# A change to a kernel

A Trainium2 kernel in raw Bass. Each change is traced through the code before it is run; then its result is given, and at the end why.

## The inputs

From the reference program:

~~~python
D_MODEL = 2048
BATCH = 1
SEQ = 256
DEPTH = 1
N_BRANCH = 4
BRANCH_WIDTH = D_MODEL // 4
LRU_WIDTH = BRANCH_WIDTH
LRU_BLOCKS = 8
LRU_BLOCK_DIM = LRU_WIDTH // LRU_BLOCKS
LRU_CONV = 4
LRU_C = 8.0
POOL_WIDTH = BRANCH_WIDTH
POOL_WINDOWS = (2, 4, 8, 16)
POOL_GROUPS = 4
POOL_GROUP_DIM = POOL_WIDTH // POOL_GROUPS
SCONV_WIDTH = BRANCH_WIDTH
SCONV_K = 3
ATTN_HEADS = 8
HEAD_DIM = BRANCH_WIDTH // ATTN_HEADS
ATTN_WIDTH = ATTN_HEADS * HEAD_DIM
Q_BLOCK = 128
D_FF = 4 * D_MODEL
EPS = 1e-6
IN_SIZES = (LRU_WIDTH, POOL_WIDTH, 3 * SCONV_WIDTH, 3 * ATTN_WIDTH, ATTN_HEADS, N_BRANCH * D_MODEL)
N_IN = sum(IN_SIZES)
HEAD_DIM_2 = 64
A_HEADS = 8
A_WIDTH = A_HEADS * HEAD_DIM_2
DILATED_PAIRS = ((128, 1), (512, 4), (2048, 16))
B_WIDTH = 512
CONV_WIDTH = 31
C_Q_HEADS = 16
C_KV_HEADS = 2
C_WIDTH = C_Q_HEADS * HEAD_DIM_2
C_WINDOW = 128
MIX_WIDTH = A_WIDTH + B_WIDTH + C_WIDTH
IN_WIDTH = sum(IN_WIDTHS)
D_FF_2 = -(-(8 * D_MODEL) // (3 * 256)) * 256
BLOCK = 128
def setup_inputs(seed=0):
    out = dict(first_inputs(seed))
    for name, value in second_inputs(seed + 1).items():
        if name != "x":
            out[name + "_2"] = value
    return out
def setup_inputs(seed=0):
    import zlib
    import numpy as np
    out = dict(_drawn_inputs(seed))
    spreads = {}
    factors = {'lru_br': 8.0,
     'lru_bi': 8.0,
     'q_norm_g': 4.522,
     'k_norm_g': 4.631,
     'norm1_g_2': 8.0,
     'a_q_g_2': 8.0,
     'a_k_g_2': 8.0,
     'conv_b_2': 26.001,
     'conv_ln_g_2': 45.395,
     'conv_ln_b_2': 43.936,
     'c_q_g_2': 8.0,
     'c_k_g_2': 8.0,
     'c_sinks_2': 129.716,
     'norm2_g_2': 6.291}
    for name, (base, spread) in spreads.items():
        noise = np.random.default_rng([zlib.crc32(name.encode()), seed]).standard_normal(out[name].shape)
        drawn = base * np.exp(spread * noise) if base else spread * noise
        out[name] = __import__('jax').numpy.asarray(drawn.astype(out[name].dtype))
    for name, factor in factors.items():
        out[name] = (out[name] * factor).astype(out[name].dtype)
    return out
~~~

## The kernel

This version passes the check below. Parts that the changes do not touch are left out, as marked.

~~~python
from contextlib import ExitStack
import numpy as np
import concourse.bass as bass
from concourse import mybir
F32 = mybir.dt.float32
F32R = mybir.dt.float32r
I32 = mybir.dt.int32
ALU = mybir.AluOpType
ACT = mybir.ActivationFunctionType
AX = mybir.AxisListType
P = 128
T = 256
MT = T // P
D = 2048
KT = D // P
NW = 512
UK = 4
UN = KT // UK
# ... lines 19 to 24 stand in the diff
HEADS = 8
HD = 64
AUG = HD + 2
FF2 = 5632
EPS = 1e-6
# ... lines 30 to 33 left out
KB = 1024
# ... lines 35 to 39 left out
R_CONV, R_CONVB, R_BR, R_BI, R_LAM, R_PSCALE, R_SC = 0, 4, 5, 6, 7, 8, 9
# ... lines 41 to 57 left out
PAIR_UNITS = KT // 2
GATE_SEVEN, DOWN_SEVEN = (3, 5), (3, 5)
FIRST_SEVEN, QUARTERS = (3, 5), 3
BRANCH_SEVEN, LATER = (3, 5), 3
def readers_before(run, who):
    return READERS[:run].count(who)
def pair_blocks(pair):
    tile, heads = GROUPS[2 * pair]
    return [(h + odd, kt, odd, i * (tile + 1) + kt)
            for i, h in enumerate(heads) for kt in range(tile + 1) for odd in range(2)]
def build(nc, t, out):
    ctx = ExitStack()
# ... lines 70 to 76 stand in the diff
        raw = at("raw", 0, [P, RAW, UK, NW])
        whi = at("whi", 32, [P, SPL, UK, NW], F32R)
        wlo = at("wlo", 48, [P, SPL, UK, NW], F32R)
        opA_hi = at("opA_hi", 64, [P, KT, T], F32R)
        opA_lo = at("opA_lo", 80, [P, KT, T], F32R)
        opB = at("opB", 96, [P, KT, 2, T], F32R)
# ... lines 83 to 94 left out
        f_raw = at("f_raw", c0 + 5, [P, KT, HEADS])
        steps = at("steps", c0 + 8, [P, 16], I32)
        gain_col = at("gain_col", c0 + 8.125, [P, KT])
        f_both = at("f_both", c0 + 5.5, [P, KT, 2, HEADS], F32R)
# ... lines 99 to 101 left out
        c1 = c0 + 8.25
# ... lines 103 to 142 left out
        assert c2 <= room, (c2, room)
# ... lines 144 to 148 left out
        acc = ctx.enter_context(nc.psum_tensor("acc", [P, 2, MT, NW], F32))
        tp = ctx.enter_context(nc.psum_tensor("tp", [P, 2, NW], F32))
        sd = ctx.enter_context(nc.psum_tensor("sd", [P, 2, NW], F32))
# ... lines 152 to 172 left out
        assert c1 + 40.5 <= room, (c1, room)
# ... lines 174 to 179 left out
        probs2 = [at("probs2_a", 150, [P, NW]), at("probs2_b", 152, [P, NW]), at("probs2_c", 64, [P, NW]),
                  at("probs3_c", c1 + 18.5, [P, NW])]
        probsT2 = [at("probsT2_a", 154, [P, NW]), at("probsT2_b", c1 + 30.5, [P, NW])]
        gain2 = at("gain2", c1, [P, D])
        silu_gate = at("silu_gate", 156, [P, MT, NW])
# ... lines 185 to 190 stand in the diff
        a_lo = [at("ag_lo", 152, [P, 2, 4, P], F32R), at("ad_lo", c1 + 4, [P, 2, 4, P], F32R)]
        vw = at("vw", 168, [P, 2, NW])
        yz = at("yz", c1 + 36, [P, 2, NW])
        q_sums = [at("q_sum", 166, [P, NW]), at("q_sum2", 148, [P, NW]), at("q_sum3", c0 + 1.5, [P, NW])]
        rstd_neg = at("rstd_neg", 150, [P, MT])
        stat2 = lambda k: smalls2[:, k * 48:(k + 1) * 48].rearrange("p (s c) -> p s c", s=3)
        negmax2, rowsum2, rinv2, sink_e = [stat2(k) for k in range(4)]
        nsink = smalls2[:, 192:208]
        bn6 = smalls2[:, 208:220].rearrange("p (m c) -> p m c", m=MT)
        bn2 = smalls2[:, 220:224].rearrange("p (m c) -> p m c", m=MT)
        bn_var, bn_root, bn_inv = [smalls2[:, 224 + 2 * k:226 + 2 * k] for k in range(3)]
        landed = [sem(f"landed{s}") for s in range(RAW)]
# ... lines 203 to 208 stand in the diff
        op_hi = sem("op_hi")
        op_lo = sem("op_lo")
        staged = sem("staged")
        x_in = [sem(f"x_in{j}") for j in range(UN)]
        x_rest = [sem(f"x_rest{j}") for j in range(2)]
# ... lines 214 to 237 left out
        f_split, f_mm, f_tok, f_abs, f_exp, f_log, f_cum, cum_mm = [
            sem("f_" + n) for n in ("split", "mm", "tok", "abs", "exp", "log", "cum", "cumm")]
# ... lines 240 to 263 left out
        class Chain:
# ... lines 265 to 270 left out
            def need(self, n):
                self.eng.wait_ge(self.s, n)
# ... lines 273 to 281 left out
        w_dn = rows_of(t["w_mlp_down"][0])
# ... lines 283 to 286 left out
        def load_unit(eng, group, j, w, kt, col, cols=NW):
            if not (isinstance(group, int) and group == 0):
                eng.wait_ge(lo_split, group * (UN * HV) + (j - RAW + 1) * HV)
            src = w[:, kt:kt + UK, col:col + cols] if isinstance(col, int) else w[:, kt:kt + UK, bass.ds(col, cols)]
            eng.dma_start(raw[:, j, :, 0:cols], src).then_inc(landed[j], 16)
        def loads_before(group):
            gates_ = sum(min(max(group - p.unit // UN, 0), 2) for p in PAIRS0)
            return group + gates_ + min(max(group - G_HEAD2, 0), 2) + max(group - G_PAIR0, 0)
        def parts(group):
            n = UK // HV if group == 0 else UK
            return [slice(k, k + n) for k in range(0, UK, n)]
        def share(k):
            return (k.stop - k.start) * HV // UK
        def hi_unit(eng, group, j, cols=NW):
            for k in parts(group):
                hi_part(eng, group, j, k, cols)
        def hi_part(eng, group, j, k, cols=NW):
            if group == 0 and j < SPL:
                eng.wait_ge(landed[j] if k.start else w_begun[j], 16)
            elif k.start == 0:
                eng.wait_ge(landed[j], loads_before(group + 1) * 16)
                eng.wait_ge(units_used, group * UN + j - SPL + 1)
            eng.activation(whi[:, j % SPL, k, 0:cols], raw[:, j, k, 0:cols], ACT.Copy).then_inc(hi_split, share(k))
        def lo_unit(eng, group, j, cols=NW):
            for k in parts(group):
                lo_part(eng, group, j, k, cols)
        def lo_part(eng, group, j, k, cols=NW):
# ... lines 314 to 321 stand in the diff
                done = group * (UN * HV) + j * HV + k.stop * HV // UK
                tiles = range(k.start, k.stop)
                eng.wait_ge(hi_split, done)
                for i in tiles:
                    for m in range(MT):
                        eng.matmul(acc[:, pair, m, 0:cols], hi[:, kt + i, m * P:(m + 1) * P], whi[:, s, i, 0:cols],
                                   start=first and i == 0, stop=False)
                        eng.matmul(acc[:, pair, m, 0:cols], lo[:, kt + i, m * P:(m + 1) * P], whi[:, s, i, 0:cols],
                                   start=False, stop=False)
                if mid and k == slice(0, UK):
                    mid()
# ... lines 333 to 339 stand in the diff
            if c < MT:
                return acc[:, group % 2, c, :]
            return (sd, tp)[group % 2][:, c - MT, :]
        def up_products(eng, group, j):
            s = j % SPL
            for k in parts(group):
                done = group * (UN * HV) + j * HV + k.stop * HV // UK
                tiles = range(k.start, k.stop)
                eng.wait_ge(hi_split, done)
                for i in tiles:
                    for c in range(CT):
                        eng.matmul(up_bank(group, c), whi[:, s, i, c * P:(c + 1) * P],
                                   opB[:, UK * j + i, :, :].rearrange("p v t -> p (v t)"),
                                   start=j == 0 and i == 0, stop=False)
                eng.wait_ge(lo_split, done)
                for i in tiles:
                    for c in range(CT):
                        mm = eng.matmul(up_bank(group, c)[:, 0:T], wlo[:, s, i, c * P:(c + 1) * P],
                                        opB[:, UK * j + i, 0, :], start=False, stop=j == UN - 1 and i == UK - 1)
            mm.then_inc(units_used, 1)
        def pair_free(eng, run, i=0, runs_a=0, runs_d=0):
            if run < 2:
                return
            who = READERS[run - 2]
            count = readers_before(run - 1, who)
            step = runs_a if who == "A" else runs_d
            eng.wait_ge(read_act if who == "A" else read_dve, count * MT + (i * (step * MT) if step else 0))
        def turn(eng, src, before):
            for m in range(MT):
                if not (isinstance(before, int) and before == 0):
                    eng.wait_ge(op_lo, before + m - 1)
                for c in range(CT):
                    tr = eng.transpose(tp[:, m, c * P:(c + 1) * P], src(m, c), ident[:, :])
                tr.then_inc(turned, 1)
        def turned_hi(eng, before, hi, kt):
            for m in range(MT):
                eng.wait_ge(turned, turns(before) + m + 1)
                eng.activation(hi[:, kt:kt + CT, m * P:(m + 1) * P],
                               tp[:, m].rearrange("p (c t) -> p c t", c=CT), ACT.Copy).then_inc(op_hi, 1)
        def turned_lo(eng, before, hi, lo, kt):
            for m in range(MT):
                eng.wait_ge(op_hi, before + m + 1)
                eng.tensor_tensor(lo[:, kt:kt + CT, m * P:(m + 1) * P],
                                  tp[:, m].rearrange("p (c t) -> p c t", c=CT),
                                  hi[:, kt:kt + CT, m * P:(m + 1) * P].bitcast(F32),
                                  ALU.subtract).then_inc(op_lo, 1)
        G_GATE0, G_LOOP, G_OUT, G_UP0, G_DLOOP, G_DLAST = 8, 13, 28, 32, 36, 60
        R_GATE0, R_LOOP, R_OUT, R_UP0, R_DLOOP, R_DLAST = 8, 16, 40, 44, 48, 72
# ... lines 388 to 401 left out
        PAIRS = []
# ... lines 403 to 463 left out
        PRODUCTS = [(s, f) for s, x in TAPS.items() for f in range(2) for _ in range(x[f][1])]
        PRODUCTS = [(s, f, sum(g == f for _, g in PRODUCTS[:n])) for n, (s, f) in enumerate(PRODUCTS)]
        def adds_through(n):
            _, f, e = PRODUCTS[n]
            last = n if e else next(k for k in range(n, len(PRODUCTS)) if PRODUCTS[k][1:] == (f, 1))
# ... lines 469 to 513 left out
        def chunk(n, width=NW):
            return slice(n * width, (n + 1) * width) if isinstance(n, int) else bass.ds(n * width, width)
        @block.sync
        def _(sp):
# ... lines 518 to 542 left out
            def x_part(j, b, landing):
                cols = slice(j * NW + b * T, j * NW + (b + 1) * T)
                sp.dma_start(xres[:, :, cols], x_rows[:, :, cols]).then_inc(landing, 16)
# ... lines 546 to 571 left out
            for i in range(3):
                for p in PAIRS0[2 * i:2 * i + 2]:
                    for v in range(p.units):
                        u = p.unit + v
                        sp.wait_ge(lo_split, (u - RAW + 1) * HV)
                        to = raw[:, u % RAW].rearrange("p (a b) c -> p a b c", a=2)
                        for b in range(2):
                            sp.dma_start(to[:, :, b, :], gate_cols[:, 2 * v:2 * v + 2, 2 * p.chunk[1] + b, chunk(i + 1)]
                                         ).then_inc(landed[u % RAW], 16)
# ... lines 581 to 588 left out
            for i in range(QUARTERS):
                for p in PAIRS1[2 * i:2 * i + 2]:
                    for v in range(p.units):
                        u = p.unit + v
                        sp.wait_ge(lo_split, (u - RAW + 1) * HV)
                        sp.dma_start(raw[:, u % RAW].rearrange("p (a b) c -> p a (b c)", a=2),
                                     w_dn[:, i * KT + 2 * v:i * KT + 2 * v + 2, chunk(p.chunk[1], 2 * NW)]
                                     ).then_inc(landed[u % RAW], 16)
# ... lines 597 to 602 left out
            for r, col in enumerate(HEAD2):
                for j in range(UN):
                    if r < 2:
                        sp.wait_ge(lo_split, (G_HEAD2 + r) * (UN * HV) + (j - RAW + 1) * HV)
                        for v in range(2):
                            sp.dma_start(raw[:, j, :, v * T:(v + 1) * T],
                                         conv_cols[:, UK * j:UK * (j + 1), v, r]).then_inc(landed[j], 16)
# ... lines 610 to 613 left out
            for p in PAIRS:
                part, n = p.chunk
                first = part and CH2_FIRST + (part - 1) * CH2_LOOP
                for v in range(p.units):
                    u = p.unit + v
                    sp.wait_ge(lo_split, (u - RAW + 1) * HV)
                    to = raw[:, u % RAW].rearrange("p (a b) c -> p a b c", a=2)
                    for b in range(2):
# ... lines 622 to 625 left out
                        sp.dma_start(to[:, :, b, :], src).then_inc(landed[u % RAW], 16)
# ... lines 627 to 635 left out
        def _(pool):
# ... lines 637 to 645 left out
            pool.affine_select(out=tri[:, :], in_=tri[:, :], compare_op=ALU.is_ge, fill=0.0, base=0,
                               pattern=[[1, P]], channel_multiplier=-1).then_inc(consts, 1)
            own.need(n2)
            pool.affine_select(out=mask[:, P:T], in_=mask[:, P:T], compare_op=ALU.is_ge, fill=NEG, base=0,
# ... lines 650 to 657 left out
            pool.iota(steps[:, :], pattern=[[1, 16]], base=1, channel_multiplier=0).then_inc(pads, 1)
# ... lines 659 to 661 left out
            for g in range(CT):
                src, dst, width = xpT[:, g, :], pool_a, 1
                while width < 2 << g:
                    lo = 2 * width - 1
                    own.done(pool.tensor_tensor(dst[:, lo:], src[:, lo:], src[:, lo - width:PP + T - width], ALU.add))
                    src, dst, width = dst[:, :], (pool_b if dst is pool_a else pool_a), 2 * width
# ... lines 668 to 686 left out
            pool.tensor_tensor(lru_z[:, :, :], lru_z[:, :, :], gbT[:, :, :], ALU.mult).then_inc(sc_gated, 1)
            pool.wait_ge(head_sum, 1)
            head_squares(1)
            def gained(run, n, gain=gainB):
                pool.wait_ge(read_dve, readers_before(run + 1, "D") * MT)
# ... lines 692 to 697 stand in the diff
            pool.iota(dist[:, 0, :], pattern=[[-1, P]], base=NW, channel_multiplier=1).then_inc(masks_raw, 1)
            pool.iota(dist[:, 1, :], pattern=[[-1, P]], base=NW, channel_multiplier=1).then_inc(masks_raw, 1)
            own.need(n0)
            pool.affine_select(out=win_mask[:, 0:P], in_=win_mask[:, 0:P], compare_op=ALU.is_ge, fill=NEG, base=-1,
                               pattern=[[1, P]], channel_multiplier=-1).then_inc(masks_ready, 1)
            pool.affine_select(out=win_mask[:, P:T], in_=win_mask[:, P:T], compare_op=ALU.is_ge, fill=NEG, base=0,
                               pattern=[[-1, P]], channel_multiplier=1).then_inc(masks_ready, 1)
            pool.wait_ge(mults_ready, 2)
            pool.affine_select(out=dil_mask[:, P:T], in_=near[:, :], compare_op=ALU.is_ge, fill=NEG, base=0,
                               pattern=[[-1, P]], channel_multiplier=1).then_inc(masks_ready, 1)
            pool.wait_ge(masks_ready, 3)
            pool.affine_select(out=near[:, :], in_=near[:, :], compare_op=ALU.is_ge, fill=0.0, base=0,
                               pattern=[[1, P]], channel_multiplier=-1).then_inc(masks_ready, 1)
            pool.affine_select(out=far[:, :], in_=far[:, :], compare_op=ALU.is_ge, fill=0.0, base=-1,
# ... lines 712 to 714 left out
            pool.wait_ge(units_used, G_HEAD2 * UN)
            pool.memset(kw[:, :, :, :], 0.0).then_inc(k_zero, 1)
            pool.wait_ge(units_used, (G_HEAD2 + len(HEAD2)) * UN)
# ... lines 718 to 724 left out
        def _(act):
            def evac(run, out, func=ACT.Copy, done=None, cols=NW):
                act.wait_ge(units_used, UN * (run + 1) if done is None else done)
                for m in range(MT):
                    act.activation(out(m), acc[:, run % 2, m, 0:cols], func, scale=rstd[:, m:m + 1]).then_inc(read_act, 1)
            def hidden_copy(run, group):
                act.wait_ge(units_used, group * UN)
                if run:
                    act.wait_ge(hidden_ready, run * 2)
                pair = (group - 1) % 2
                for h, banks in enumerate((acc[:, pair], (sd, tp)[pair])):
                    act.activation(hid_low[:, 2 * h:2 * h + 2, :], banks[:, :, T:2 * T], ACT.Copy).then_inc(hidden_low, 1)
            def hidden_hi(run, c):
                for h in range(2):
                    act.wait_ge(hidden_ready, run * 2 + h + 1)
                    act.activation(opA_hi[:, c * CT + 2 * h:c * CT + 2 * h + 2, :], hidT[:, 2 * h:2 * h + 2, :],
                                   ACT.Copy).then_inc(op_hi, 1)
            def seven_high(p, v):
                u, n = p.unit + v, sevens_before(p, v)
                act.wait_ge(landed[u % RAW], loads_before(u // UN + 1) * 16)
                if last_seven(p, v):
                    act.wait_ge(units_used, last_seven(p, v))
                act.activation(seven_hi[:, 0, :], raw[:, u % RAW, 0, :], ACT.Copy)
                act.activation(seven_hi[:, 1:3, :], raw[:, u % RAW, 2:4, :], ACT.Copy).then_inc(hi_split, 1)
# ... lines 749 to 751 left out
                act.activation(seven_hi[:, 5:7, :], p.t_sum[:, 2:4, :], ACT.Copy).then_inc(hi_split, 1)
            def sums_high(op, x, n):
                act.wait_ge(a_made, n + 1)
                act.activation(a_hi[op][:, x, :, :], a_sums[n >= SUMS0][:, :, :], ACT.Copy).then_inc(a_high, 1)
# ... lines 756 to 758 left out
            def q_copy(p):
                act.wait_ge(units_used, p.unit + p.seven[-1] + 1)
# ... lines 761 to 764 left out
                elif p.n:
                    last = (PAIRS1 if p.kind == "scaled" else PAIRS)[p.n - 1]
                    act.wait_ge(*((bank_read, 4 * last.n + 1) if last.kind == "gate" else (combined, last.combined + 4)))
                act.activation(p.q_sum[:, :], sd[:, 0, :], ACT.Copy).then_inc(q_copied, 1)
            def side_copy(n, out):
                act.wait_ge(side_turned, n + 1)
                rows = out.shape[0]
                act.activation(out, tp[0:rows, n % 2].rearrange("p (c t) -> p c t", c=CT), ACT.Copy).then_inc(side_read, 1)
# ... lines 773 to 788 left out
            def exps(a, g):
                tile, heads = GROUPS[g]
                width = (tile + 1) * P
                act.wait_ge(max_ready, a.first + g + 1)
                if a.first + g >= 3:
                    act.wait_ge(p_turned, a.first + g - 2)
# ... lines 795 to 798 left out
                if a.sinks:
                    c = first_column(g)
                    e = a.sinks[1][:, c:c + len(heads)]
                    act.wait_ge(sink_arg, a.first - len(GROUPS) + g + 1)
                    act.activation(e, e, ACT.Exp).then_inc(sink_exp, 1)
            def copy_probsT(a, g):
                act.wait_ge(p_turned, a.first + g + 1)
                if a.first + g >= 2:
                    act.wait_ge(pv_done, (a.first + g) // 2)
                act.activation(a.probsT[g % 2][:, :], sd[:, 1, :], ACT.Copy).then_inc(pT_ready, 1)
            def mixed_hi(a, tile, hi, kt, done):
                act.wait_ge(pv_done, pairs_before(a, tile))
                act.activation(hi[:, kt:kt + CT, tile * P:(tile + 1) * P],
                               a.out(tile).rearrange("p (c t) -> p c t", c=CT), ACT.Copy).then_inc(done, 1)
# ... lines 813 to 824 left out
            def first_hi(j, b):
                act.wait_ge(turned, T_XN + j * MT + b + 1)
                for c in range(2):
                    k = j * CT + 2 * b + c
                    ins = act.activation(opA_hi[:, k, :], tp[:, b, c * T:(c + 1) * T], ACT.Copy,
                                         scale=gain_col[:, k:k + 1])
                ins.then_inc(op_hi, 1)
            act.dma_start(gain_rows[0:KT, :], t["norm_mix_g"][0].rearrange("(k p) -> k p", p=P)).then_inc(gain_landed, 16)
            act.wait_ge(gain_turned, 1)
            act.activation(gain_col[:, :], sd[:, 0, 0:KT], ACT.Copy).then_inc(gain_ready, 1)
# ... lines 835 to 848 left out
            def side(s):
                if s == 3:
                    act.wait_ge(f_in, 16)
                    act.activation(f_hi, f_raw[:, :, :], ACT.Copy).then_inc(f_split, 1)
                if s == 4:
# ... lines 854 to 856 left out
                    act.activation(par[:, :, :], sd[:, 0, 0:CT * NPAR].rearrange("p (c r) -> p c r", c=CT),
                                   ACT.Copy).then_inc(par_ready, 1)
                if s == 5:
                    act.wait_ge(f_mm, 1)
                    act.activation(f_heads[0:2 * HEADS, :], sd[0:2 * HEADS, 1, 0:T], ACT.Copy).then_inc(f_rows, 1)
                if s == 6:
                    act.wait_ge(f_mm, 2)
                    for m in range(MT):
                        act.activation(ftok[:, m * HEADS:(m + 1) * HEADS], sd[:, 1, T + m * HEADS:T + (m + 1) * HEADS],
                                       ACT.Copy, scale=rstd[:, m:m + 1]).then_inc(f_tok, 1)
                    channel_copy(0, xaT, LP)
                if s == 8:
                    evac(1, lambda m: stage[:, m, :])
                    act.wait_ge(f_abs, 1)
                    act.activation(sp_e[:, :], sp_abs[:, :], ACT.Exp, scale=-1.0).then_inc(f_exp, 1)
                    act.wait_ge(lam_abs, 1)
                    act.activation(l_e[:, :], l_abs[:, :], ACT.Exp, scale=-1.0).then_inc(lam_exp, 1)
# ... lines 874 to 887 left out
                if s == 17:
                    act.wait_ge(z_ready, CT)
                    for c in range(CT):
                        act.activation(lru_r[:, c, :], lru_r[:, c, :], ACT.Exp, scale=l_c[:, c:c + 1]).then_inc(a_ready, 1)
# ... lines 892 to 901 left out
                if s == 25:
                    act.wait_ge(h_ready, CT)
                    act.activation(opB_hi[:, 0:CT, :], lru_u[:, :, :], ACT.Copy).then_inc(y_hi, 1)
                if s == 26:
                    head_root_of(0)
                    act.wait_ge(pool_mm, 1)
                    for c in range(CT):
                        act.activation(opB_hi[:, CT + c, :], sd[:, c // 2, (c % 2) * T:(c % 2 + 1) * T], ACT.Copy,
                                       scale=par[:, c, R_PSCALE:R_PSCALE + 1]).then_inc(y_hi, 1)
# ... lines 911 to 915 left out
                if s == 31:
                    act.wait_ge(sc_gated, 1)
                    act.activation(opB_hi[:, 2 * CT:3 * CT, :], lru_z[:, :, :], ACT.Copy).then_inc(y_hi, 1)
# ... lines 919 to 945 left out
            def sigmoids(p):
                for b in range(2):
                    for m in range(MT):
                        act.wait_ge(gate_summed, 4 * p.n + 2 * b + m + 1)
                        act.activation(gates[:, 2 * p.chunk[1] + b, m, :], acc[:, b, m, :], ACT.Sigmoid,
                                       scale=rstd[:, m:m + 1]).then_inc(read_act, 1)
            def merged_hi(c):
# ... lines 953 to 955 left out
                if c == 0:
                    act.wait_ge(lo_split, (PAIRS0[-1].unit + BRANCH_SEVEN[-1] + 1) * HV)
# ... lines 958 to 1003 left out
            for i in range(QUARTERS):
# ... lines 1005 to 1016 left out
                for c in range(UN):
                    g = i * 2 * UN + G_DLOOP + UN + c
                    for j in range(UN):
                        hi_unit(act, g, j)
                        if c and j == 0:
                            hidden_copy((i + 1) * UN + c - 1, g)
                        if c and j == 1:
# ... lines 1024 to 1032 stand in the diff
                        hidden_hi(4 * UN - 1, 3)
                    if n == 0 and j == 2:
                        act.wait_ge(combined, 6 * len(PAIRS1))
                        act.wait_ge(staged, 4 * MT)
                        act.dma_start(gainB[:, :], t["norm1_g_2"][0].partition_broadcast(P)).then_inc(gain_in[1], 16)
                    if n and j == 0:
                        act.wait_ge(read_dve, readers_before(R_DLAST + n, "D") * MT)
# ... lines 1040 to 1042 left out
            def evac2(r, out, func=ACT.Copy):
                evac(R_HEAD2 + r, out, func, (G_HEAD2 + r + 1) * UN, head2_cols(HEAD2[r]))
            def tp_copy(name, out, scale=1.0):
                b, n = tp_use(name)
                act.wait_ge(tp_full[b], n + 1)
                act.activation(out, tp[:, b].rearrange("p (c t) -> p c t", c=CT), ACT.Copy,
                               scale=scale).then_inc(tp_free[b], 1)
# ... lines 1050 to 1052 left out
            def keys_copy(name, out, norm):
# ... lines 1054 to 1056 left out
                for e in range(2):
# ... lines 1058 to 1061 left out
                    ins = act.activation(dst, src, ACT.Copy, scale=head_gain(norm)[rows])
                ins.then_inc(tp_free[b], 1)
            def head2_squares(n):
                run, src, _, width = NORMS2[n]
                act.wait_ge(read_act, readers_before(R_HEAD2 + run + 1, "A") * MT)
# ... lines 1067 to 1069 left out
            def conv_products(s):
                for n, (step, f, e) in enumerate(PRODUCTS):
                    if step == s:
# ... lines 1073 to 1077 left out
                        for c in range(2):
                            act.activation(tap_ring[:, n % RING, c, :], hT[:, 2 * f + c, k:k + T], ACT.Copy,
                                           scale=par[:, 2 * f + c, R_CONV2 + k:R_CONV2 + k + 1]).then_inc(tap_made, 1)
            def conv_inputs(f):
                act.wait_ge(units_used, (G_HEAD2 + f + 1) * UN)
                for m in range(MT):
                    act.activation(u_sb[:, m, :], acc[:, (R_HEAD2 + f) % 2, m, 0:T], ACT.Copy, scale=rstd[:, m:m + 1])
                    act.activation(sig_sb[:, m, :], acc[:, (R_HEAD2 + f) % 2, m, T:2 * T], ACT.Sigmoid,
                                   scale=rstd[:, m:m + 1]).then_inc(read_act, 1)
# ... lines 1087 to 1089 left out
            def side2(s):
# ... lines 1091 to 1096 left out
                if s in (6, 10):
# ... lines 1098 to 1100 left out
                    act.activation(hT[:, 2 * f:2 * f + 2, CP:CP + T], tp[:, b].rearrange("p (c t) -> p c t", t=T),
                                   ACT.Copy).then_inc(tp_free[b], 1)
# ... lines 1103 to 1119 left out
                if s == CONF_STEP:
                    b, n = tp_use("n1")
                    act.wait_ge(tp_free[b], n + 1)
                    for c in range(CT):
                        act.activation(silT[:, c, :], silT[:, c, :], ACT.Silu, bias=par[:, c, R_LNB:R_LNB + 1],
                                       scale=par[:, c, R_LNG:R_LNG + 1]).then_inc(silu_done, 1)
                    act.wait_ge(silu_done, CT)
                if s == CONF_STEP:
                    act.activation(opA_hi[:, K_CONV:K_CONV + CT, :], silT[:, :, :], ACT.Copy).then_inc(conf_hi, 1)
# ... lines 1129 to 1168 left out
            def silu_gates(p):
# ... lines 1170 to 1172 left out
                for m in range(MT):
                    act.wait_ge(bank_read, 4 * p.n + m + 1)
                    act.activation(silu_gate[:, m, :], acc[:, 0, m, :], ACT.Silu, scale=rstd[:, m:m + 1]).then_inc(silu_in, 1)
            for p in PAIRS:
                for v in range(p.units):
# ... lines 1178 to 1185 left out
                    if v == 2 and p.n and PAIRS[p.n - 1].kind == "gate":
                        turned_hi(act, T_HID2 + (p.turned - 1) * MT, opA_hi, PAIRS[p.n - 1].chunk[1] * CT)
                    if (p.n, v - 1) in A_SUMS:
                        k, _, x = A_SUMS[p.n, v - 1]
                        sums_high(k, x, SUMS1 + list(A_SUMS).index((p.n, v - 1)))
                    if p.n == 0 and v == UN:
                        act.wait_ge(rstd_done, 4)
                        act.activation(q_sums[2][:, 0:MT], rstd[:, :], ACT.Silu)
                    if v == p.units - 1:
# ... lines 1195 to 1204 stand in the diff
            def side_turn(n, blocks):
                if n < 2:
                    pe.wait_ge(op_lo, T_YD)
                else:
                    pe.wait_ge(side_read, n - 1)
# ... lines 1210 to 1219 left out
            def lru_products(w):
                for c in range(CT):
                    mm = pe.matmul(sd[:, c // 2, (c % 2) * T:(c % 2 + 1) * T], w[:, c, :], lru_u[:, c, :],
                                   start=True, stop=True)
                mm.then_inc(lru_mm, 1)
            def qk(a, g):
                tile, heads = GROUPS[g]
                width = (tile + 1) * P
                if a.first + g:
                    pe.wait_ge(s_ready, a.first + g)
                for i, h in enumerate(heads):
                    mm = pe.matmul(sd[:, 0, i * width:(i + 1) * width], a.q(h)[:, tile * P:(tile + 1) * P],
                                   a.k(h)[:, 0:width], start=True, stop=True)
                mm.then_inc(qk_done, 1)
            def turn_probs(a, g):
                pe.wait_ge(p_scaled, a.first + g + 1)
                if a.first + g:
                    pe.wait_ge(pT_ready, a.first + g)
# ... lines 1238 to 1240 left out
            def pv(a, pair):
                tile = GROUPS[2 * pair][0]
                pe.wait_ge(pT_ready, a.first + 2 * pair + 2)
                for h, kt, odd, b in pair_blocks(pair):
                    o = a.out(tile)[odd * HD:(odd + 1) * HD, h // 2 * P:(h // 2 + 1) * P]
                    mm = pe.matmul(o, a.v(h, kt), a.probsT[odd][:, b * P:(b + 1) * P], start=kt == 0, stop=kt == tile)
                mm.then_inc(pv_done, 1)
# ... lines 1248 to 1261 left out
            def side(s):
# ... lines 1263 to 1269 left out
                if s == 3:
                    pe.wait_ge(f_split, 2)
                    for kt in range(KT):
                        pe.matmul(sd[0:2 * HEADS, 1, 0:T], f_both[:, kt, :, :].rearrange("p v h -> p (v h)"), opA_hi[:, kt, :],
                                  start=kt == 0, stop=False)
                        mm = pe.matmul(sd[0:HEADS, 1, 0:T], f_hi[:, kt, :], opA_lo[:, kt, :], start=False, stop=kt == KT - 1)
                    mm.then_inc(f_mm, 1)
# ... lines 1277 to 1307 left out
                if s == 24:
                    pe.wait_ge(pooled, CT)
                    pe.wait_ge(g_ready, CT)
                    for c in range(CT):
                        mm = pe.matmul(sd[:, c // 2, (c % 2) * T:(c % 2 + 1) * T], pw_sb[:, c, :],
                                       xpT[:, c, PP:], start=True, stop=True)
                    mm.then_inc(pool_mm, 1)
# ... lines 1315 to 1337 left out
            def mid(s):
# ... lines 1339 to 1348 left out
            pe.transpose(sd[:, 0, 0:KT], gain_rows[0:KT, :], ident[0:KT, 0:KT]).then_inc(gain_turned, 1)
# ... lines 1350 to 1384 left out
            def plain_products(p, v, hi, lo):
                u = p.unit + v
                s, first, last = u % SPL, v == 0, v == p.units - 1
                pe.wait_ge(hi_split, (u + 1) * HV)
# ... lines 1389 to 1392 left out
                def low(b, m, a):
# ... lines 1394 to 1396 left out
                if first or last:
                    for b, m in banks:
# ... lines 1399 to 1402 left out
                        pe.wait_ge(lo_split, (u + 1) * HV)
                        for a in range(2):
                            mm = low(b, m, a)
                        if last and (b, m) != banks[-1]:
                            mm.then_inc(bank_done, 1)
                else:
# ... lines 1409 to 1411 left out
                    pe.wait_ge(lo_split, (u + 1) * HV)
                    for a in range(2):
                        for b, m in banks:
                            mm = low(b, m, a)
                mm.then_inc(units_used, 1)
            def seven_products(p, v, hi, lo):
                u = p.unit + v
                first, last, x = v == p.seven[0], v == p.seven[-1], p.places.index(v)
# ... lines 1420 to 1435 left out
                for done, products in ((1, own), (2, made)):
                    pe.wait_ge(hi_split, u * HV + done)
# ... lines 1438 to 1440 left out
                    pe.wait_ge(lo_split, u * HV + done)
                    for bank, (a_h, a_l), i, alone in products:
                        mm = pe.matmul(bank, a_h, seven_lo[:, i, :], start=False, stop=alone and last)
                mm.then_inc(units_used, 1)
# ... lines 1445 to 1447 left out
            def gate_turn(i, last=False):
                for p in PAIRS0[2 * i:2 * i + 2]:
                    for v in range(p.units):
                        (seven_products if v in p.seven else plain_products)(p, v, opA_hi, opA_lo)
                for k in range(NB):
                    pair_free(pe, R_LOOP + NB + k, i, NB, NB)
                    unit_products(pe, G_LOOP + NB + i * 5, k, k % 2, opB_hi, opB_lo, CT * k, True, True)
                    if last and k < NB - 1:
# ... lines 1456 to 1458 left out
            gate_turn(2, last=True)
            for n in range(UN):
                for j in range(UN):
                    if n == 0:
                        xn_ready(j, T_MERGED)
                    products(G_OUT + n, R_OUT + n, j, opA_hi, opA_lo, UK * j)
# ... lines 1465 to 1477 left out
            for i in range(QUARTERS):
                for p in PAIRS1[2 * i:2 * i + 2]:
                    for v in range(p.units):
                        if p.chunk[1] == 0 and v % 2 == 0:
                            pe.wait_ge(op_lo, i * (UN * MT) + T_HID + (v // 2 + 1) * MT)
                        (seven_products if v in p.seven else plain_products)(p, v, opA_hi, opA_lo)
# ... lines 1484 to 1488 left out
                        if c == 0 and j == 0:
                            pe.wait_ge(combined, p.combined + 3)
                            pe.wait_ge(q_copied, p.order + 1)
                        up_products(pe, i * (2 * UN) + G_DLOOP + r, j)
            for n in range(UN):
# ... lines 1494 to 1500 stand in the diff
                b, n = tp_use(name)
                if n:
                    pe.wait_ge(tp_free[b], n)
                for c, x in enumerate(blocks):
                    tr = pe.transpose(tp[:, b, c * P:(c + 1) * P], x, ident[:, :])
# ... lines 1506 to 1564 left out
            for u, (kt, n, first, last) in enumerate(OUT2):
                run = out2_run(u)
# ... lines 1567 to 1572 left out
                unit_products(pe, G_OUT2 + u // UN, u % UN, run % 2, opA_hi, opA_lo, kt, first, last,
                              mid=lambda: mid2(8 * UN + u))
                side2(8 * UN + u)
            for p in PAIRS:
                hi, lo = (opB_hi, opB_lo) if p.op == 0 else (opA_hi, opA_lo)
# ... lines 1578 to 1589 left out
        def _(dve):
# ... lines 1591 to 1650 left out
            def score_step(a, g):
                tile, heads = GROUPS[g]
                width, n, c = (tile + 1) * P, len(heads), first_column(g)
                dve.wait_ge(qk_done, a.first + g + 1)
                if a.first + g:
                    dve.wait_ge(p_ready, a.cols + c)
# ... lines 1657 to 1659 left out
                dve.wait_ge(s_ready, a.first + g + 1)
# ... lines 1661 to 1668 left out
                dve.wait_ge(max_ready, a.first + g + 1)
                dve.tensor_tensor(a.sinks[1][:, c:c + n], a.negmax[:, c:c + n], floor, ALU.subtract).then_inc(sink_arg, 1)
            def scale_probs(a, g):
                tile, heads = GROUPS[g]
                width, n, c = (tile + 1) * P, len(heads), first_column(g)
                cols = slice(c, c + n)
                dve.wait_ge(p_ready, a.cols + c + n)
                if a.sinks:
                    dve.wait_ge(sink_exp, a.first - len(GROUPS) + g + 1)
# ... lines 1678 to 1682 left out
            def mixed_lo(a, tile, hi, lo, kt):
# ... lines 1684 to 1688 left out
                dve.tensor_tensor(lo[:, k, tokens], a.out(tile).rearrange("p (c t) -> p c t", c=CT),
                                  hi[:, k, tokens].bitcast(F32), ALU.subtract).then_inc(
# ... lines 1691 to 1704 left out
            def side(s):
# ... lines 1706 to 1762 left out
                if s == 16:
                    dve.wait_ge(units_used, 16)
# ... lines 1765 to 1809 left out
            def branch_part(n, k, run, done, i=0):
                dve.wait_ge(units_used, done)
# ... lines 1812 to 1824 left out
            def gained(norm, run, n):
# ... lines 1826 to 1829 left out
                for m in range(MT):
                    dve.wait_ge(read_dve, readers_before(run, "D") * MT + m + 1)
                    dve.tensor_tensor(stage[:, m, :], xres[:, m, chunk(n)], gainB[:, chunk(n)], ALU.mult).then_inc(staged, 1)
            def seven_low(p, v):
                u, n = p.unit + v, sevens_before(p, v)
                w = raw[:, u % RAW]
                dve.wait_ge(landed[u % RAW], loads_before(u // UN + 1) * 16)
                if last_seven(p, v):
                    dve.wait_ge(lo_split, last_seven(p, v) * HV)
# ... lines 1839 to 1845 left out
                if last_seven(p, v):
                    dve.wait_ge(units_used, last_seven(p, v))
                dve.wait_ge(hi_split, u * HV + 1)
                dve.tensor_tensor(seven_lo[:, 0, :], w[:, 0, :], seven_hi[:, 0, :].bitcast(F32), ALU.subtract)
                dve.tensor_tensor(seven_lo[:, 1:3, :], w[:, 2:4, :], seven_hi[:, 1:3, :].bitcast(F32),
                                  ALU.subtract).then_inc(lo_split, 1)
                dve.wait_ge(hi_split, u * HV + 2)
                dve.wait_ge(t_made, 3 * n + 3)
                dve.tensor_tensor(seven_lo[:, 3:7, :], p.t_sum[:, :, :], seven_hi[:, 3:7, :].bitcast(F32),
                                  ALU.subtract).then_inc(lo_split, 1)
            def operand_sums(op, unit, n, free):
                hi, lo = ((opB_hi, opB_lo), (opA_hi, opA_lo))[op]
                kt = slice(2 * unit, 2 * unit + 2)
                if free:
                    dve.wait_ge(units_used, free)
                a_full, a_sum = a_fulls[n >= SUMS0], a_sums[n >= SUMS0]
                if SUM_LOWS[n]:
                    dve.wait_ge(lo_split, SUM_LOWS[n] * HV)
# ... lines 1864 to 1887 left out
            def combine(p):
                dve.wait_ge(units_used, p.unit + p.seven[-1] + 1)
# ... lines 1890 to 1902 left out
            def bank_wait(p, b, m):
                if b and m:
                    dve.wait_ge(units_used, p.unit + p.units)
                else:
                    dve.wait_ge(bank_done, 3 * p.order + 2 * b + m + 1)
            def bank_to_x(p, b, m):
                x = xres[:, m, chunk(2 * p.chunk[1] + b)]
                bank_wait(p, b, m)
                if p.kind == "scaled":
                    dve.scalar_tensor_tensor(x, acc[:, b, m, :], rstd_sq[:, m:m + 1], x, ALU.mult, ALU.add).then_inc(read_dve, 1)
                else:
                    dve.tensor_tensor(x, acc[:, b, m, :], x, ALU.add).then_inc(bank_read, 1)
# ... lines 1915 to 2004 left out
            def hidden_squares(run, group):
                pair = (group - 1) % 2
                for h, banks in enumerate((acc[:, pair], (sd, tp)[pair])):
                    dve.wait_ge(hidden_low, run * 2 + h + 1)
                    dve.tensor_tensor(hidT[:, 2 * h:2 * h + 2, :], banks[:, :, 0:T], hid_low[:, 2 * h:2 * h + 2, :],
                                      ALU.add).then_inc(read_dve, 1)
                for h in range(2):
                    x = hidT[:, 2 * h:2 * h + 2, :]
                    dve.wait_ge(read_dve, (readers_before(R_UP0 + run_of(run), "D")) * MT + h + 1)
# ... lines 2014 to 2016 left out
            def hidden_lo(run, c):
                for h in range(2):
                    dve.wait_ge(op_hi, T_HID + run * MT + h + 1)
# ... lines 2020 to 2022 left out
            def add_scaled(run, n, done):
                dve.wait_ge(units_used, done)
# ... lines 2025 to 2027 left out
            def add_to_x(run, n, done):
                dve.wait_ge(units_used, done)
# ... lines 2030 to 2064 left out
            for i in range(QUARTERS):
                for p in PAIRS1[2 * i:2 * i + 2]:
                    for v in range(p.units):
# ... lines 2068 to 2071 left out
                        else:
                            lo_unit(dve, (p.unit + v) // UN, v % UN)
# ... lines 2074 to 2084 left out
                for c in range(UN):
                    g = i * 2 * UN + G_DLOOP + UN + c
                    for j in range(UN):
                        if c == 0 and j == 0:
                            banks_to_x(PAIRS1[2 * i + 1], lambda b, m: b == 0)
                        lo_unit(dve, g, j)
# ... lines 2091 to 2095 left out
                        if c and j == 0:
                            hidden_squares((i + 1) * UN + c - 1, g)
                        if c and j == 1:
                            hidden_lo((i + 1) * UN + c - 1, c - 1)
                        if c == UN - 1 and i + 1 < QUARTERS:
# ... lines 2101 to 2107 stand in the diff
                        hidden_lo(4 * UN - 1, 3)
                    if n and j == 0:
                        add_scaled(R_DLAST + n - 1, n - 1, (G_DLAST + n) * UN)
                        gained(1, R_DLAST + n - 1, n - 1)
                    if n and j == 2:
# ... lines 2113 to 2131 left out
            def product_add(n):
# ... lines 2133 to 2137 left out
                if e == 1:
                    first = next(k for k, x in enumerate(PRODUCTS) if x[1:] == (f, 0))
                    before = tap_ring[:, first % RING]
# ... lines 2141 to 2154 left out
            def side2(s):
# ... lines 2156 to 2221 left out
                if s == CONF_STEP:
                    dve.wait_ge(conf_hi, 1)
                    dve.tensor_tensor(opA_lo[:, K_CONV:K_CONV + CT, :], silT[:, :, :],
                                      opA_hi[:, K_CONV:K_CONV + CT, :].bitcast(F32), ALU.subtract).then_inc(conf_lo, 1)
# ... lines 2226 to 2238 left out
            def finish_first(p):
                if p.kind == "down":
                    bank_to_x(p, 0, 0)
                else:
                    bank_wait(p, 0, 0)
                    dve.tensor_tensor(acc[:, 0, 0, :], acc[:, 0, 0, :], p.q_sum[:, :], ALU.add).then_inc(bank_read, 1)
            def finish(p):
# ... lines 2246 to 2251 left out
                dve.tensor_tensor(acc[:, 0, 1, :], acc[:, 0, 1, :], vw[:, 1, :], ALU.subtract).then_inc(bank_read, 1)
                dve.wait_ge(combined, p.combined + 3)
                for m in range(MT):
                    bank_wait(p, 1, m)
                    dve.tensor_tensor(stage[:, m, :], acc[:, 1, m, :], yz[:, m, :], ALU.add).then_inc(bank_read, 1)
# ... lines 2257 to 2260 left out
            for p in PAIRS:
                for v in range(p.units):
# ... lines 2263 to 2266 left out
                    else:
                        lo_unit(dve, (p.unit + v) // UN, (p.unit + v) % UN)
# ... lines 2269 to 2275 left out
                    if v == 2 and p.n and PAIRS[p.n - 1].kind == "gate":
                        turned_lo(dve, T_HID2 + (p.turned - 1) * MT, opA_hi, opA_lo, PAIRS[p.n - 1].chunk[1] * CT)
# ... lines 2278 to 2285 left out
                    if v == p.units - 1:
                        combine(p)
            sums_to_x(PAIRS[-1])
            finish_first(PAIRS[-1])
            finish(PAIRS[-1])
# ... lines 2291 to 2297 stand in the diff
        arrays[f"in_{name}"] = a
        t[name] = nc.dram_tensor(f"in_{name}", a.shape, mybir.dt.from_np(a.dtype), kind="ExternalInput").ap()
    out = nc.dram_tensor("out_x", (1, T, D), F32, kind="ExternalOutput").ap()
    build(nc, t, out)
    r = run_bass_kernel_spmd(nc, [arrays], core_ids=[0])
    return r.results[0]["out_x"]
~~~

## The check

Each version is built for the chip and then run in the instruction-level simulator with its race detector on. The run must end, and the outputs must be finite and agree with the reference within bounds. A version can fail by a data race, a semaphore race, a deadlock, NaN or inf, wrong values, a read of memory that it has not written, or a refusal by the build. The simulator fills memory that was never written with NaN and refuses most reads of bytes that still belong to an earlier tile.

## Change 1, to the kernel above

~~~diff
--- before.py
+++ after.py
@@ -19,6 +19,7 @@
 RAW = 4
 SPL = 2
 HV = 2
+ADD_RING, ADD_AHEAD = 3, 2
 W = 512
 CT = W // P
 NB = 4
@@ -70,7 +71,7 @@
     with ctx:
         sem = lambda name: ctx.enter_context(nc.semaphore(name))
         base = -(-nc.sbuf_base // 32) * 32
-        room = (nc.sbuf_usable_end - base) // KB - 1
+        room = (nc.sbuf_usable_end - base) // KB
         ctx.enter_context(nc.sbuf_tensor("arena", [P, room * 256], F32))
         def at(name, kb, shape, dtype=F32):
             return nc.alloc_sbuf_tensor_at(name, shape, dtype, offset=base + int(kb * KB))
@@ -185,6 +186,7 @@
         t_sums = [at("t_sum", 148, [P, 4, NW]), at("t_sum2", 160, [P, 4, NW])]
         seven_hi = at("seven_hi", c1 + 8, [P, 7, NW], F32R)
         seven_lo = at("seven_lo", c1 + 22, [P, 7, NW], F32R)
+        added_lo = at("added_lo", c1 + 8, [P, ADD_RING, UK, NW], F32R)
         a_fulls = [at("a_full", 152, [P, 2, T]), at("a_full2", 164, [P, 2, T])]
         a_sums = [at("a_sum", 154, [P, 4, P]), at("a_sum2", 166, [P, 4, P])]
         a_hi = [at("ag_hi", 148, [P, 2, 4, P], F32R), at("ad_hi", c1, [P, 2, 4, P], F32R)]
@@ -203,6 +205,8 @@
         hi_split = sem("hi_split")
         lo_split = sem("lo_split")
         units_used = sem("units_used")
+        lo_begun = sem("lo_begun")
+        lo_added = sem("lo_added")
         read_act = sem("read_act")
         read_dve = sem("read_dve")
         turned = sem("turned")
@@ -314,8 +318,9 @@
             eng.wait_ge(hi_split, group * (UN * HV) + j * HV + k.stop * HV // UK)
             eng.tensor_tensor(wlo[:, j % SPL, k, 0:cols], raw[:, j, k, 0:cols],
                               whi[:, j % SPL, k, 0:cols].bitcast(F32), ALU.subtract).then_inc(lo_split, share(k))
-        def unit_products(eng, group, j, pair, hi, lo, kt, first, last, cols=NW, mid=None):
+        def unit_products(eng, group, j, pair, hi, lo, kt, first, last, cols=NW, mid=None, low=None):
             s = j % SPL
+            low = wlo[:, s] if low is None else low
             for k in parts(group):
                 if mid and k.start:
                     mid()
@@ -333,7 +338,7 @@
                 eng.wait_ge(lo_split, done)
                 for i in tiles:
                     for m in range(MT):
-                        mm = eng.matmul(acc[:, pair, m, 0:cols], hi[:, kt + i, m * P:(m + 1) * P], wlo[:, s, i, 0:cols],
+                        mm = eng.matmul(acc[:, pair, m, 0:cols], hi[:, kt + i, m * P:(m + 1) * P], low[:, i, 0:cols],
                                         start=False, stop=last and i == UK - 1)
             mm.then_inc(units_used, 1)
         def up_bank(group, c):
@@ -692,6 +697,13 @@
                 for m in range(MT):
                     pool.tensor_tensor(stage[:, m, :], xres[:, m, chunk(n)], gain[:, chunk(n)],
                                        ALU.mult).then_inc(staged, 1)
+            for k in range(UN * UN):
+                pool.wait_ge(lo_begun, k + 1)
+                n, j = k // UN, k % UN
+                for h in range(2):
+                    kt = QUARTERS * KT + UK * j + 2 * h
+                    pool.dma_start(added_lo[:, k % ADD_RING, 2 * h:2 * h + 2, :], w_dn[:, kt:kt + 2, chunk(n)],
+                                   accum_op=ALU.add).then_inc(lo_added, 16)
             pool.wait_ge(staged, 8 * MT)
             pool.memset(hT[:, :, 0:CP], 0.0).then_inc(pads2, 1)
             n0 = own.mark(pool.memset(win_mask[:, :], 0.0))
@@ -1024,9 +1036,18 @@
                             hidden_hi((i + 1) * UN + c - 1, c - 1)
                         if c == UN - 1 and i + 1 < QUARTERS:
                             first_sums_high(i + 1, j)
+            def low_begin(k):
+                if k >= UN * UN:
+                    return
+                act.wait_ge(landed[k % RAW], loads_before(G_DLAST + k // UN + 1) * 16)
+                act.wait_ge(units_used, G_DLAST * UN + max(k - ADD_RING + 1, 0))
+                act.activation(added_lo[:, k % ADD_RING], raw[:, k % RAW], ACT.Copy, scale=-1.0).then_inc(lo_begun, 1)
+            for k in range(ADD_AHEAD):
+                low_begin(k)
             for n in range(UN):
                 for j in range(UN):
                     hi_unit(act, G_DLAST + n, j)
+                    low_begin(n * UN + j + ADD_AHEAD)
                     if n == 0 and j == 0:
                         hidden_copy(4 * UN - 1, G_DLAST)
                     if n == 0 and j == 1:
@@ -1195,10 +1216,10 @@
                         q_copy(p)
         @block.tensor
         def _(pe):
-            def products(group, run, j, hi, lo, kt, mid=None):
+            def products(group, run, j, hi, lo, kt, mid=None, low=None):
                 if j == 0:
                     pair_free(pe, run)
-                unit_products(pe, group, j, run % 2, hi, lo, kt, j == 0, j == UN - 1, mid=mid)
+                unit_products(pe, group, j, run % 2, hi, lo, kt, j == 0, j == UN - 1, mid=mid, low=low)
             def stage_operand(c, before, staged_by):
                 pe.wait_ge(staged, staged_by)
                 turn(pe, lambda m, b: stage[:, m, b * P:(b + 1) * P], before)
@@ -1494,7 +1515,7 @@
                 for j in range(UN):
                     if n == 0:
                         xn_ready(j, T_HID + 12 * MT)
-                    products(G_DLAST + n, R_DLAST + n, j, opA_hi, opA_lo, UK * j)
+                    products(G_DLAST + n, R_DLAST + n, j, opA_hi, opA_lo, UK * j, low=added_lo[:, (n * UN + j) % ADD_RING])
                     if n and j == 0:
                         stage_operand(n - 1, T_XN3 + (n - 1) * MT, (4 + n) * MT)
             def tp_turn(name, blocks):
@@ -2101,7 +2122,9 @@
                             first_sums(i + 1, j)
             for n in range(UN):
                 for j in range(UN):
-                    lo_unit(dve, G_DLAST + n, j)
+                    dve.wait_ge(hi_split, ((G_DLAST + n) * UN + j + 1) * HV)
+                    dve.wait_ge(lo_added, (n * UN + j + 1) * 32)
+                    dve.sem_inc(lo_split, HV)
                     if n == 0 and j == 0:
                         hidden_squares(4 * UN - 1, G_DLAST)
                     if n == 0 and j == 1:
@@ -2291,7 +2314,7 @@
 def kernel(**inputs):
     import concourse.bacc as bacc
     from concourse.bass_utils import run_bass_kernel_spmd
-    nc = bacc.Bacc("TRN2", target_bir_lowering=False, num_devices=1, dynamic_dma_scratch_size=1024)
+    nc = bacc.Bacc("TRN2", target_bir_lowering=False, num_devices=1, dynamic_dma_scratch_size=2048)
     arrays, t = {}, {}
     for name, a in inputs.items():
         a = np.ascontiguousarray(a)
~~~

### Trace

1. The diff, hunk by hunk.
 - New constants `ADD_RING, ADD_AHEAD = 3, 2`.
 - `room` loses its `- 1`; in the last hunk the DMA scratch goes from 1024 to 2048.
 - New tensor `added_lo` at `c1 + 8`, F32R, [128, 3, 4, 512].
 - New semaphores `lo_begun` and `lo_added`.
 - `unit_products` takes `low`, defaulting to `wlo[:, s]`.
 - Pool gains 16 trips of `wait_ge(lo_begun, k + 1)`, each issuing two accumulating DMAs from `w_dn` into `added_lo`, each with `then_inc(lo_added, 16)`.
 - ACT gains `low_begin`: two calls ahead, then one after each `hi_unit` of G_DLAST.
 - PE `products` passes `low` through; the G_DLAST products read `added_lo[:, k % 3]`.
 - DVE drops 16 `lo_unit` calls for two waits and `dve.sem_inc(lo_split, HV)`.

2. Space. `added_lo` is 3·4·512·4 = 24576 bytes per partition, so c1+8 to c1+32 KiB. The code asserts `c1 + 40.5 <= room`, so the tensor lies inside the arena. The scratch grows by 1 KiB while `room` gives back 1 KiB of slack. How `sbuf_usable_end` accounts for scratch is not printed, so the exact total cannot be formed. The new tensor does not raise the highest printed offset.

3. Who else owns c1+8 to c1+32? `seven_hi` is c1+8 to c1+22 and `seven_lo` c1+22 to c1+36; `probs3_c` and `probsT2_b` also fall in the range, as does no part of `gain2` (c1 to c1+8) or `yz` (c1+36). Can ACT overwrite `seven_hi` while the previous phase reads it? `low_begin(0)` waits `units_used` ≥ 60·4 = 240, which is every product before G_DLAST. DVE's reads of `seven_hi` precede the `lo_split` increments that those products waited for. The attention buffers are used in the second half, whose products come after these on PE. Later occupants' own waits are partly left out. Nothing printed collides.

4. Values and operands. ACT writes Copy(-1·raw) rounded to F32R, that is minus `whi`. The DMA adds the DRAM value, giving w minus its rounded part, as `lo_part` did. Rows are `QUARTERS * KT + UK * j + 2 * h`: 48+0 for k=0, and 48+12+2 = 62, two rows, for the last half. D_FF/128 = 64, so 62:64 is in bounds. The Trainium skill's DMA page puts both accumulation and a cast to float32r on the GpSimd path, and Pool issues these. `low[:, i, 0:cols]` is [128, 512], the shape of the old `wlo` operand.

5. Ring reuse. `low_begin(k)` waits `units_used >= 240 + max(k - 2, 0)`. For k=3 it is 241, so unit 0 is finished and slot 0 is free. For k=9 it is 247, so units 0 to 6 are done and slot 0 (unit 6) is free. For k=15 it is 253, covering unit 12, again slot 0. The products' reads are closed by that wait.

6. Raw reuse. Does a reload of `raw` overtake ACT's second read? Reloads wait on `lo_split`, which DVE now raises after `hi_split` and `lo_added`. The final DMA of unit k starts only after `lo_begun` k+1, which follows the ACT read. This holds if `lo_added` really tells that unit k's DMAs are done; step 9 returns to that.

7. Deadlock. ACT's `low_begin(0)` and `low_begin(1)` need 240 units, all of whose high and low parts are earlier on ACT and DVE. The hidden copies for run 15 come at n=0, j=0 and j=1, after `low_begin(2)` and `low_begin(3)`. `low_begin(3)` needs unit 0 finished: it reads the first chunk of opA, whose hidden run 12 was prepared in the previous loop. `low_begin(5)` needs 243, unit 2, whose operand is run 14, also prepared earlier. Unit 3 needs run 15, and `low_begin(6)` asks for it only after `hidden_hi(4 * UN - 1, 3)`. At n=1, j=0 DVE waits for unit 4; `low_begin(4)` was issued after `hi_unit` 2 with bound 242. Pool's later `staged >= 8 * MT` needs DVE to continue, which does not need Pool past the loop. No cycle appears.

8. `sem_inc` on DVE. It may run ahead of earlier Vector work, so could it satisfy PE's wait for unit 239 early? Its own wait for `lo_added` rests on `low_begin(0)`, which waits for 240 finished units. The earlier `lo_split` increments were therefore already consumed. Counts agree: HV = 2 per unit, the value one `lo_unit` of a group other than 0 adds.

9. Now `lo_added`. Each unit adds 32, and DVE waits `(n * UN + j + 1) * 32` for unit k. Are DMAs of the next unit already in flight then?
 - ACT runs `low_begin(0)` and `low_begin(1)` back to back with the same `units_used` bound, 240. `low_begin(2)` also has bound 240.
 - Pool wakes at `lo_begun` 1, issues two DMAs, wakes at 2 and issues two more. It never waits on `lo_added`.
 - DVE's wait for 32 therefore stands while four DMAs, able to add 64, are outstanding; with k=2 issued it is six and 96.
 - The skill's DMA page says each of the 16 engines posts its own +1, that nothing orders DMAs across the engines, and that two in-flight DMAs on one semaphore can let the first wait pass before the first has landed. It asks for one semaphore per in-flight slot.
 - One concrete schedule: some engines finish units 0 and 1 while others still hold unit 0. The early increments for unit 1 make up 32. DVE then raises `lo_split`, and PE reads `added_lo[:, 0]` with some partitions still at minus `whi`.
 
 Sharing the queue does not close it, because completion is not ordered across engines. By contrast, weights use `landed[j]`, one per raw slot, with each reload gated by `lo_split`.

10. Could another wait bound the flight to one unit? For k=3, ACT waits on unit 0's products, but units 1 and 2 are already issuable. In the middle, k=8 needs 246 units, leaving units 6 and 7 as possible companions. At the end, units 14 and 15 may be outstanding together. The overlap recurs through the sequence; only the very last wait, 512, takes every increment.

11. Weighing. Space, indices, values, ring reuse and progress hold on the printed lines. The standing fault is `dve.wait_ge(lo_added, (n * UN + j + 1) * 32)`, which increments of later units can meet. The data race on `added_lo` and the early release of `raw` are its consequences, and the semaphore is the earlier link. Two matters could overturn the forecast: a detector that treats one Pool queue as ordered would let this through, and the unseen space total could be refused. The forecast is a semaphore race.

Verdict before the run: it fails with a semaphore race (chance of passing: 30 in 100).

### Result

The version failed with a semaphore race.

~~~text
SemaphoreRace: DVE (I-19504) waits for semaphore $108 lo_added >= 32, which can be met by Pool (I-1361) (incremented it to 16), Pool (I-1362) (incremented it to 32) and also by Pool (I-1364) (incremented it to 48), Pool (I-1365) (incremented it to 64): on hardware the wait may pass after either.
~~~

## Trying a fix

Step 9 found it: DVE's wait on $108 `lo_added` >= 32 needs unit 0's I-1361 and I-1362, but unit 1's I-1364 and I-1365 can supply increments. One semaphore per `ADD_RING` slot separates them and, unlike a Pool wait between units, keeps the overlap.

~~~diff
--- before.py
+++ after.py
@@ -207,5 +207,5 @@
         units_used = sem("units_used")
         lo_begun = sem("lo_begun")
-        lo_added = sem("lo_added")
+        lo_added = [sem(f"lo_added{s}") for s in range(ADD_RING)]
         read_act = sem("read_act")
         read_dve = sem("read_dve")
@@ -704,5 +704,5 @@
                     kt = QUARTERS * KT + UK * j + 2 * h
                     pool.dma_start(added_lo[:, k % ADD_RING, 2 * h:2 * h + 2, :], w_dn[:, kt:kt + 2, chunk(n)],
-                                   accum_op=ALU.add).then_inc(lo_added, 16)
+                                   accum_op=ALU.add).then_inc(lo_added[k % ADD_RING], 16)
             pool.wait_ge(staged, 8 * MT)
             pool.memset(hT[:, :, 0:CP], 0.0).then_inc(pads2, 1)
@@ -2124,5 +2124,5 @@
                 for j in range(UN):
                     dve.wait_ge(hi_split, ((G_DLAST + n) * UN + j + 1) * HV)
-                    dve.wait_ge(lo_added, (n * UN + j + 1) * 32)
+                    dve.wait_ge(lo_added[(n * UN + j) % ADD_RING], ((n * UN + j) // ADD_RING + 1) * 32)
                     dve.sem_inc(lo_split, HV)
                     if n == 0 and j == 0:
~~~

Unit k+3 shares unit k's semaphore, but `low_begin(k + 3)` waits for unit k's products, which follow DVE's wait through `lo_split`; its increments therefore come after that wait. Each wait counts both DMAs of every unit so far in its slot. The risks are two more semaphores against an unprinted total, and a fault hidden behind the first, such as the ordering of `sem_inc` or the accumulated F32R values. A pass is likely. Chance of passing: 77 in 100.

The patched version passed the check.

The pass confirms that DVE's waits and slot reuse are ordered in the simulator, and that the build accepts two more semaphores; the patched version was not run on a chip. The patch cures the fault, adds no order beyond it and gives up no overlap. The alternative place is Pool's loop, where a wait on `lo_added` between units would also serve but would run one unit at a time.

## Why change 1 failed

The deciding rule is on the Trainium skill's DMA page: the engines of a DMA finish independently, so with two DMAs in flight on one semaphore a wait for the first one's count can pass before the first has landed; the page asks for one semaphore per in-flight slot. Before the change, `lo_split` rose with DVE's own subtraction, on its completion, and no DMA stood between.

A chip would be harmed (not run): by that page's rule PE could read `added_lo` before every partition has its addition.

The trace in hindsight. The forecast was right, by the cause that the message names; step 9 decided it.

Step 7's conclusion of no cycle stands. At n=1, j=0 DVE does wait for unit 4: its `lo_added` wait there is for k = 4, which `low_begin(4)` feeds, and `add_scaled` then asks for 244, units 0 to 3.

The result settles step 11's doubts: the build did not refuse the space, and one Pool queue did not count as ordered. Step 3 rested partly on left-out waits; the patched version's pass supports steps 2 and 3 in the simulator.

Step 11 is false in counting an early release of `raw` among the consequences, and step 6 made the reuse of `raw` depend on more than it needs. The units before k can add at most 32·k, so a wait for 32·(k + 1) needs an increment from unit k or later. Pool issues that only after `lo_begun` reaches k + 1, when ACT has read that slot; the DMAs read `w_dn`, not `raw`.

Steps 5 and 11 are false in taking ring reuse as sound. The wait on `units_used` closes the products' reads of a slot, but with the single `lo_added` unit k's products could run while some of unit k's own additions were still outstanding, so ACT's write of that slot for unit k + 3 could meet them.

To carry over. When a change lets several DMAs run ahead on one semaphore, count the increments that can be outstanding at each wait; if a later transfer's can meet an earlier wait, look for an order that puts the later transfer after that wait or after the increments that it counts, or for one semaphore per ring slot, with slot reuse ordered in the same way.
